# A change to a kernel

A Trainium2 kernel in Tile. Each change is traced through the code before it is run; then its result is given, and at the end why.

## The inputs

From the reference program:

~~~python
D_MODEL = 1024
BATCH = 1
SEQ = 256
DEPTH = 2
BLOCK = 128
EPS = 1e-6
ML_HEADS = 4
ML_HEAD_DIM = 128
ML_WIDTH = ML_HEADS * ML_HEAD_DIM
ML_CONV = 4
SG_GROUPS = 4
SG_GROUP_DIM = 128
SG_WIDTH = SG_GROUPS * SG_GROUP_DIM
FOX_HEADS = 4
FOX_HEAD_DIM = 128
FOX_WIDTH = FOX_HEADS * FOX_HEAD_DIM
DIFF_HEADS = 4
DIFF_QK_DIM = 64
DIFF_V_DIM = 128
DIFF_WIDTH = DIFF_HEADS * DIFF_V_DIM
ROPE_THETA = 500000.0
ROPE_DIMS = DIFF_QK_DIM // 4
D_FF = 2816
N_EXPERTS = 8
TOP_K = 2
D_FF_EXPERT = 3584
EVEN_SPLITS = (ML_WIDTH, ML_WIDTH, ML_WIDTH, ML_WIDTH, 2 * ML_HEADS, SG_WIDTH, SG_WIDTH)
ODD_SPLITS = (FOX_WIDTH, FOX_WIDTH, FOX_WIDTH, FOX_HEADS,
              DIFF_HEADS * 2 * DIFF_QK_DIM, DIFF_HEADS * 2 * DIFF_QK_DIM, DIFF_WIDTH)
EVEN_PROJ = sum(EVEN_SPLITS)
ODD_PROJ = sum(ODD_SPLITS)
kernel_name = "hybrid_mlstm_gmlp_fox_diff_moe"
~~~

The reference program's inputs, by name, type and shape:

~~~text
x: float32 [1, 256, 1024]
even_norm_mix: float32 [1, 1024]
even_w_in: float32 [1, 1024, 3080]
even_ml_conv_w: float32 [1, 4, 1024]
even_ml_conv_b: float32 [1, 1024]
even_ml_gate_b: float32 [1, 2, 4]
even_ml_norm_g: float32 [1, 512]
even_sg_norm_g: float32 [1, 512]
even_sg_w: float32 [1, 4, 128, 128]
even_sg_b: float32 [1, 4, 128]
even_w_out: float32 [1, 1024, 1024]
even_norm_ffn: float32 [1, 1024]
ffn_w_gate_up: float32 [1, 1024, 5632]
ffn_w_down: float32 [1, 2816, 1024]
odd_norm_mix: float32 [1, 1024]
odd_w_in: float32 [1, 1024, 3076]
odd_fox_f_b: float32 [1, 4]
odd_diff_lambda: float32 [1, 4, 64]
odd_diff_norm_g: float32 [1, 128]
odd_w_out: float32 [1, 1024, 1024]
odd_norm_ffn: float32 [1, 1024]
moe_w_router: float32 [1, 1024, 8]
moe_w_gate_up: float32 [1, 8, 1024, 7168]
moe_w_down: float32 [1, 8, 3584, 1024]
final_norm: float32 [1024]
~~~

## The kernel

This version passes the check below. Parts that the changes do not touch are left out, as marked.

~~~python
import math
from contextlib import ExitStack, contextmanager
import numpy as np
import concourse.bass as bass
import concourse.tile as tile
from concourse import mybir
from concourse._compat import with_exitstack
F32 = mybir.dt.float32
F32R = mybir.dt.float32r
BF16 = mybir.dt.bfloat16
I32 = mybir.dt.int32
AF = mybir.ActivationFunctionType
OP = mybir.AluOpType
AX = mybir.AxisListType
PSUM = bass.MemoryType.PSUM
D = 1024
S = 256
H = 4
EPS = 1e-6
DFF = 2816
NE = 8
# ... lines 22 to 32 stand in the diff
C_CONVW = 32
C_CONVB = 64
C_SGB = 72
C_MLG = 76
C_DNG = 80
C_GI = 81
C_GF = 82
C_FF = 83
C_COS = 84
C_SIN = 100
N_CONST = 116
@with_exitstack
def body(ctx: ExitStack, tc: tile.TileContext, x_in, cst_in, lam_in, sgg_in, sgw_in, eg_in, fg_in, wr_in, fin_in,
         ew_s, ew_t, ew_o, ff_gu, ff_d, ow_s, ow_t, ow_o, moe_gu, moe_d, out):
    nc = tc.nc
    PE, ACT, DVE, POOL, SP = nc.tensor, nc.scalar, nc.vector, nc.gpsimd, nc.sync
    const = ctx.enter_context(tc.tile_pool(name="const", bufs=1))
    main = ctx.enter_context(tc.tile_pool(name="main", bufs=1))
    hl_p = ctx.enter_context(tc.tile_pool(name="hl", bufs=HL_BUFS))
    raw_p = ctx.enter_context(tc.tile_pool(name="raw", bufs=1))
    pre_stack = ctx.enter_context(ExitStack())
    pre = pre_stack.enter_context(tc.tile_pool(name="pre", bufs=1, side="right"))
    ring = [(raw_p, f"raw{i}") for i in range(RAW_BUFS)]
    spare = [ring.pop() for _ in range(SPARE)]
    def more_slots(n):
        p = ctx.enter_context(tc.tile_pool(name=f"raw_{len(ring)}", bufs=1, reuse_waits="tile"))
        ring.extend((p, f"raw{len(ring)}") for _ in range(n))
    def take(shape, dt, keep=False):
        p, name = slot = ring.pop(0)
        if not keep:
            ring.append(slot)
        r = p.tile(shape, dt, name=name)
        return (r, slot) if keep else r
    def load(*srcs):
        r, slot = take([128, 1024], F32, keep=True)
        n = 1024 // len(srcs)
        for i, src in enumerate(srcs):
            SP.dma_start(r[:, i * n:(i + 1) * n], src)
        return r, slot
    def split(half, cuts=1):
        r, slot = half
        hi = hl_p.tile([128, 1024], F32R, name="whi")
        p, name = spare[0]
        lo = p.tile([128, 1024], F32R, name=name)
        ring.append(spare.pop(0))
        spare.append(slot)
        n = 1024 // cuts
        for i in range(0, 1024, n):
# ... lines 81 to 98 stand in the diff
                hi, lo, done = split(raw, cuts)
            n = 2048 // k
            for i in range(k // 2):
                tiles.append((hi[:, i * n:(i + 1) * n], lo[:, i * n:(i + 1) * n]))
        if log is not None:
            log.append(done)
        return tiles
    def mm3(o, a, b, first, last):
# ... lines 107 to 112 stand in the diff
        return pair[0][:, k, sl], pair[1][:, k, sl]
    TS = (slice(0, 128), slice(128, 256))
    NS = (slice(0, 512), slice(512, 1024))
    cst = const.tile([128, N_CONST], F32, name="cst")
    ACT.dma_start(cst, cst_in)
    x_sb, x_slots = zip(*(take([128, D], F32, keep=True) for _ in range(2)))
    w0 = []
    for n in range(2):
        for t in range(2):
            SP.dma_start(x_sb[t][:, NS[n]], x_in[:, t, NS[n]])
        w0.append(load(ew_s[0][n]))
# ... lines 124 to 126 left out
    POOL.memset(ident, 0.0)
    POOL.affine_select(ident, ident, pattern=[[-1, 128]], base=0, channel_multiplier=1,
                       compare_op=OP.not_equal, fill=1.0)
    ones = const.tile([128, 128], F32, name="ones")
    DVE.memset(ones, 1.0)
    mhalf = const.tile([128, 8], F32, name="mhalf")
    ACT.activation(mhalf, ones[:, :8], AF.Copy, scale=-0.5)
# ... lines 134 to 136 left out
    POOL.affine_select(sel, ones[:4, None, :128].to_broadcast([4, 4, 128]), pattern=[[-1, 4], [0, 128]], base=0,
                       channel_multiplier=1, compare_op=OP.is_equal, fill=0.0)
    def junk(n, pool=pre):
        return pool.tile([128, 512], BF16, name="junk")[:, :n]
    def rms_scale(pool, ss, n, name, w, gain=1.0):
        ms = pool.tile([128, w], F32, name=name + "_ms")
        DVE.tensor_scalar(ms, ss, 1.0 / n, EPS, op0=OP.mult, op1=OP.add)
        r = pool.tile([128, w], F32, name=name + "_r")
        POOL.tensor_tensor(r, ms, mhalf[:, :w], op=OP.pow)
        if gain != 1.0:
            r2 = pool.tile([128, w], F32, name=name + "_r2")
            DVE.tensor_scalar(r2, r, gain, None, op0=OP.mult)
            return r2
        return r
    def scale_split(p, g, dst, k0, t):
        f = pre.tile([128, 4, 128], F32, name="ssplit", bufs=2)
        scaled = DVE.tensor_mul(f, p, g[:, :, None].to_broadcast([128, 4, 128]))
        hi, lo = (d[:, k0:k0 + 4, TS[t]] for d in dst)
        return scaled, ACT.activation(hi, f, AF.Copy), DVE.tensor_sub(lo, f, hi.bitcast(F32))
    @contextmanager
    def behind(*instructions):
        with ExitStack() as st:
            for i in instructions:
                st.enter_context(tc.issue_after(i.ins))
            yield
    class Norm:
        def __init__(self, psum, idx):
            self.psum, self.idx, self.n = psum, idx, 0
            self.hT = (main.tile([128, 8, 256], F32R, name="hTh"), main.tile([128, 8, 256], F32R, name="hTl"))
            self.ss = pre.tile([128, 2, 2], F32, name="nss", bufs=2)
        def half(self, t, n, added=None, mm=None):
# ... lines 168 to 170 left out
        def turn(self, t, n):
            xs = x_sb[t][:, NS[n]]
            p = self.psum.tile([128, 4, 128], F32, name="wk")
            for k in range(4):
                transpose(p[:, k], xs[:, k * 128:(k + 1) * 128])
            c0 = C_NORM + 8 * self.idx + 4 * n
            self.last = scale_split(p, cst[:, c0:c0 + 4], self.hT, 4 * n, t)
            if (t, n) != (1, 0):
                self.square(t, n)
# ... lines 180 to 198 left out
    def split_T(psum, y, dst, k0, t, scale=None):
        p = psum.tile([128, 4, 128], F32, name="wk")
# ... lines 201 to 208 left out
    def proj_tok(hT, src0, src1, psum, t_outer=False):
        acc = [psum.tile([128, 512], F32, name="acc") for _ in range(2)]
        w = []
        for kg, src in enumerate((src0, src1)):
# ... lines 213 to 222 left out
    def proj_chan(hT, src, psum, tag="acc", mid=None, **kw):
        acc = [psum.tile([128, 256], F32, name=tag) for _ in range(2)]
# ... lines 225 to 232 left out
    def gate_weights(pool, raw, width, groups):
        hi, lo = (pool.tile([128, 8, width], F32R, name=n) for n in ("gwh", "gwl"))
# ... lines 235 to 240 left out
    def gate_proj(gw, hT, psum, mid=None):
        g = psum.tile([gw[0].shape[2], 256], F32, name="wk")
# ... lines 243 to 250 left out
        ACT.activation(az, az, AF.Exp, scale=-1.0)
        ACT.activation(az, az, AF.Ln, bias=1.0)
        lf = pool.tile([n, 256], F32, name="lsf")
        DVE.tensor_scalar(lf, z, bias, 0.0, op0=OP.add, op1=OP.min)
        DVE.tensor_sub(lf, lf, az)
        return lf
    def x_add(acc, t, n):
        xs = x_sb[t][:, NS[n]]
        return DVE.tensor_add(xs, acc, xs)
    def out_proj(yT, src, psum, done):
        acc = [[psum.tile([128, 512], F32, name="acc") for _ in range(2)] for _ in range(2)]
# ... lines 262 to 268 left out
        for t in range(2):
            for n in range(2):
                for k in range(4, 8):
                    mm = mm3(acc[t][n], cols(yT, k, TS[t]), (w[k][0][:, NS[n]], w[k][1][:, NS[n]]), False, k == 7)
                with behind(*wait):
                    added = x_add(acc[t][n], t, n)
                wait = done(t, n, added, mm) or ()
    def even_mixer(psum, pool, nm):
        hT = nm.hT
        qk = []
        for i in range(4):
            if i == 0:
                acc = proj_chan(hT, None, psum, after=nm.lasts, loaded=w0, cuts=2)
                nm.bcast()
            else:
                with behind(*nm.last):
                    acc = proj_chan(hT, ew_s[i], psum)
# ... lines 286 to 327 left out
        ACT.activation(fl_r, fl_r, AF.Exp, scale=-1.0)
        va = [pool.tile([128, 4, 129], F32, name=f"va{t}") for t in range(2)]
        acc = proj_tok(hT, ew_t[0], ew_t[1], psum)
        for t in range(2):
            DVE.memset(va[t][:, :, 128:129], 1.0)
            ACT.activation(va[t][:, :, 0:128], acc[t].rearrange("p (h d) -> p h d", h=4), AF.Copy,
                           scale=nm.r[:, t:t + 1])
        cp = psum.tile([128, 2, 3, 4], F32, name="wk")
# ... lines 336 to 345 left out
            mp = psum.tile([128, 4, 128], F32, name="wk")
# ... lines 347 to 354 left out
        kp = psum.tile([128, 4, 128], F32, name="wk")
# ... lines 356 to 361 left out
            c_ps = psum.tile([128, 2, 129], F32, name="wk")
# ... lines 363 to 368 left out
            sp = psum.tile([128, 4, 128], F32, name="wk")
# ... lines 370 to 375 left out
                n_ps = psum.tile([128, 2, 129], F32, name="wk")
# ... lines 377 to 382 left out
                    i_ps = psum.tile([128, 2, 129], F32, name="wk")
# ... lines 384 to 404 left out
        POOL.affine_select(sgm, sgm, pattern=[[0, 4], [1, 128]], base=0, channel_multiplier=-1,
                           compare_op=OP.is_ge, fill=0.0)
        sgg = pool.tile([128, 512], F32, name="sgg")
        SP.dma_start(sgg, sgg_in.to_broadcast([128, 512]))
        acc = proj_tok(hT, ew_t[2], ew_t[3], psum)
# ... lines 410 to 418 left out
            mp = psum.tile([128, 4, 128], F32, name="wk")
# ... lines 420 to 425 left out
        yT = (main.tile([128, 8, 256], F32R, name="yTh"), main.tile([128, 8, 256], F32R, name="yTl"))
        acc = proj_tok(hT, ew_t[4], ew_t[5], psum)
# ... lines 428 to 436 left out
        acc = proj_tok(hT, ew_t[6], ew_t[7], psum, t_outer=True)
# ... lines 438 to 444 left out
    def ffn(psum, pool, nm, done):
        hT = nm.hT
        acc = None
        NP = DFF // 256
        acts = {}
        def up(p):
            a = (pool.tile([128, 2, 256], F32R, name="ah", bufs=3), pool.tile([128, 2, 256], F32R, name="al", bufs=3))
            gu = []
# ... lines 453 to 456 left out
            for i in range(2):
                g, u = gu.pop(0) if gu else proj_chan(hT, ff_gu[2 * p + i], psum, "wk")
                gs = pool.tile([128, 256], F32, name="gs", bufs=2)
# ... lines 460 to 462 left out
                at = pool.tile([128, 256], F32, name="at", bufs=2)
# ... lines 464 to 468 left out
        def down(p):
            w = split_block(ff_d[p], 2)
            a = acts.pop(p)
            for k in range(2):
                for t in range(2):
                    for n in range(2):
                        mm3(acc[t][n], cols(a, k, TS[t]), (w[k][0][:, NS[n]], w[k][1][:, NS[n]]),
                            p == 0 and k == 0, False)
# ... lines 477 to 487 left out
        for p in range(NP):
            up(p)
            if p == 1:
                acc = [[psum.tile([128, 512], F32, name="acc") for _ in range(2)] for _ in range(2)]
# ... lines 492 to 494 left out
    def odd_mixer(psum, nm, release):
        hT = nm.hT
        stack = [ExitStack() for _ in range(3)]
        late, mid, pool = (st.enter_context(tc.tile_pool(name=n, bufs=1, side="right"))
# ... lines 499 to 504 left out
        after = [(nm.last[1], nm.added)]
# ... lines 506 to 508 left out
        for i in range(4):
            with behind(*(nm.last if i else ())):
                acc = proj_chan(hT, ow_s[i], psum, after=None if i else after)
# ... lines 512 to 523 left out
        left = pool.tile([36, 4, 256], F32, name="left")
# ... lines 525 to 548 left out
        def softmax_rows(lp, nk, n):
            lg = mid.tile([128, n, 256], F32, name="lg", bufs=3)
            mx = mid.tile([128, n], F32, name="mx", bufs=2)
            nm_ = mid.tile([128, n], F32, name="nm", bufs=2)
            sm = mid.tile([128, n], F32, name="sm", bufs=3)
# ... lines 554 to 563 left out
            p = psum.tile([128, 2, 128], F32, name="wk")
# ... lines 565 to 570 left out
        for t in range(2):
            nk = 128 * (t + 1)
            for hh in range(2):
                lp = psum.tile([128, 2, 256], F32, name="wk")
# ... lines 575 to 585 left out
        for i in range(2):
            acc = proj_tok(hT, ow_t[2 * i], ow_t[2 * i + 1], psum)
            d = mid.tile([128, 4, 256], F32, name=f"dT{i}")
            for t in range(2):
# ... lines 590 to 593 left out
                pr = mid.tile([128, 4, 8, 8], F32, name="pr", bufs=2)
# ... lines 595 to 600 left out
                p = psum.tile([128, 4, 128], F32, name="wk")
# ... lines 602 to 606 left out
        for t in range(2):
            nk = 128 * (t + 1)
            for hh in range(2):
                sm = []
                for j in range(2):
                    js = slice(64 * j, 64 * j + 64)
                    lp = psum.tile([128, 2, 256], F32, name="wk")
                    for i in range(2):
                        h = 2 * hh + i
                        PE.matmul(lp[:, i, :nk], dT[0][js, h, TS[t]], dT[1][js, h, :nk], start=True, stop=True)
                    sm.append(softmax_rows(lp, nk, 2))
                (pe0, rs0), (pe1, rs1) = sm
                r1 = mid.tile([128, 2], F32, name="r1", bufs=2)
                DVE.tensor_scalar(r1, rs1, nlam, None, op0=OP.mult)
                for i in range(2):
                    pd = pe0[:, i, :nk]
                    DVE.tensor_scalar(pd, pd, rs0[:, i:i + 1], None, op0=OP.mult)
                    DVE.scalar_tensor_tensor(pd, pe1[:, i, :nk], r1[:, i:i + 1], pd, op0=OP.mult, op1=OP.add)
# ... lines 625 to 627 left out
        yT = (main.tile([128, 8, 256], F32R, name="yTh"), main.tile([128, 8, 256], F32R, name="yTl"))
        def values(i, name, t_outer):
            acc = proj_tok(hT, ow_t[2 * i], ow_t[2 * i + 1], psum, t_outer)
            v = []
            for t in range(2):
                vt = late.tile([128, 4, 128], F32, name="val", bufs=3)
                ACT.activation(vt, acc[t].rearrange("p (h d) -> p h d", h=4), AF.Copy, scale=nm.r[:, t:t + 1])
                v.append(vt)
            return v
        def pv(P, v, t):
            o = psum.tile([128, 4, 128], F32, name="wk")
            for h in range(4):
                for b in range(t + 1):
                    PE.matmul(o[:, h], P[t, h][:, b], v[b][:, h], start=b == 0, stop=b == t)
            return o
        v = values(2, "fv", False)
        for t in range(2):
            o = pv(foxP, v, t)
            y = late.tile([128, 512], F32, name="t512", bufs=3)
            for hh in range(2):
                DVE.tensor_mul(y[:, hh * 256:(hh + 1) * 256].rearrange("p (h d) -> p h d", h=2), o[:, 2 * hh:2 * hh + 2],
                               foxR[t, hh][:, :, None].to_broadcast([128, 2, 128]))
            split_T(psum, y, yT, 0, t)
        v = values(3, "dv", True)
        for t in range(2):
            o = pv(dP, v, t)
            ss = late.tile([128, 4], F32, name="dss", bufs=2)
            for h in range(4):
                ACT.activation(junk(128), o[:, h], AF.Square, accum_out=ss[:, h:h + 1])
            r = rms_scale(late, ss, 128, "d", 4, 1.0 - LAMBDA_INIT)
            y = late.tile([128, 512], F32, name="t512", bufs=3)
            DVE.tensor_mul(y.rearrange("p (h d) -> p h d", h=4), o, r[:, :, None].to_broadcast([128, 4, 128]))
            split_T(psum, y, yT, 4, t, cst[:, C_DNG:C_DNG + 1].to_broadcast([128, 4]))
        stack[0].close()
        return yT
# ... lines 663 to 672 stand in the diff
            POOL.affine_select(self.tri, ones, pattern=[[1, 128]], base=0, channel_multiplier=-1,
                               compare_op=OP.is_gt, fill=0.0)
            self.hh = main.tile([128, 2, D], F32R, name="hTh")
            self.hl = main.tile([128, 2, D], F32R, name="hTl")
            self.gr = pool.tile([128, 2, 8, 2], F32, name="gr")
            self.selm = pool.tile([128, 2, 8], F32, name="selm")
            self.pos = pool.tile([128, 2, 8], F32, name="pos")
            self.ss = pool.tile([128, 2, 2], F32, name="rss")
            bank = psum.tile([128, 2, 128], F32, name="acc")
# ... lines 682 to 687 stand in the diff
                self.split(t, n)
                if n == 1:
                    with behind(self.split_done):
                        return self.rank(0),
            elif n == 0:
                self.position(0)
                self.oh = self.one_hot(0, 0)
                self.split(t, n)
                return self.marked,
            else:
                with behind(mm):
                    a = self.transposed(1, 0)
                turned = [self.copied[0]]
                self.early = [self.squared, added]
                with behind(*self.copied):
                    b = self.transposed(1, 1)
                turned += [self.copied[0]]
# ... lines 705 to 711 stand in the diff
                self.split(1, 1)
                with behind(self.split_done):
                    self.rank(1)
                with behind(last, filled):
                    last = self.busy(3)
                with behind(last):
# ... lines 718 to 725 stand in the diff
                i = PE.matmul(self.spare, ones, ones, start=True, stop=True)
            return i
        def transposed(self, t, n):
            p = self.psum.tile([128, 4, 128], F32, name="wk")
            for k in range(4):
                i = transpose(p[:, k], x_sb[t][:, 512 * n + k * 128:512 * n + (k + 1) * 128])
            xT = self.rt.tile([128, 4, 128], F32, name="xT", bufs=2)
            self.copied = [i, ACT.activation(xT, p, AF.Copy)]
            return xT
        def logits(self, t, n, xT):
            for k in range(4):
                i = PE.matmul(self.lp[t], xT[:, k], wr[:, 4 * n + k], start=n == 0 and k == 0,
                              stop=n == 1 and k == 3)
            return i
        def split(self, t, n):
            xs = x_sb[t][:, NS[n]]
            with behind(self.copied[1]):
# ... lines 743 to 761 stand in the diff
            last = PE.matmul(pp[:, t], self.tri, self.selm[:, t], start=True, stop=t == 0)
            if t:
# ... lines 764 to 784 stand in the diff
            lg, lr = rt.tile([128, 2, 8], F32, name="rl2"), self.lg
            for t in range(2):
                DVE.tensor_scalar(lg[:, t], lr[:, t], r[:, t:t + 1], None, op0=OP.mult)
            mx = rt.tile([128, 2], F32, name="rmx")
            DVE.reduce_max(mx, lg, axis=AX.X)
            DVE.tensor_sub(lg, lg, mx[:, :, None].to_broadcast([128, 2, 8]))
            ACT.activation(lg, lg, AF.Exp)
            DVE.tensor_mul(lg, lg, self.selm)
# ... lines 793 to 993 stand in the diff
        ss = pool.tile([128, 2, 2], F32, name="fss")
        ms = pool.tile([128, 2], F32, name="fms")
        r = pool.tile([128, 2], F32, name="fr")
        xf = [tmp[:, NS[t]] for t in range(2)]
        o = [pool.tile([128, 512], F32, name=n) for n in ("ah", "al")]
        for t in range(2):
            ACT.activation(junk, x_sb[t][:, NS[0]], AF.Square, accum_out=ss[:, t, 0:1])
            DVE.tensor_scalar(ms[:, t:t + 1], ss[:, t, 0:1], 1.0 / D, EPS, op0=OP.mult, op1=OP.add)
            POOL.tensor_mul(xf[t], x_sb[t][:, NS[0]], fbc[:, NS[0]])
        ACT.activation(junk, x_sb[0][:, NS[1]], AF.Square, accum_out=ss[:, 0, 1:2])
        x1 = x_sb[1][:, NS[1]]
        last = DVE.scalar_tensor_tensor(o[1], x1, 1.0, x1, op0=OP.mult, op1=OP.mult, accum_out=ss[:, 1, 1:2])
        for t in range(2):
            POOL.tensor_scalar(ms[:, t:t + 1], ss[:, t, 1:2], 1.0 / D, ms[:, t:t + 1], op0=OP.mult, op1=OP.add)
            POOL.tensor_tensor(r[:, t:t + 1], ms[:, t:t + 1], mhalf[:, 0:1], op=OP.pow)
        for t in range(2):
            rows = out[t * 128:(t + 1) * 128]
            ACT.activation(xf[t], xf[t], AF.Copy, scale=r[:, t:t + 1])
            ACT.dma_start(rows[:, NS[0]], xf[t])
            with behind(last):
                DVE.scalar_tensor_tensor(o[t], x_sb[t][:, NS[1]], r[:, t:t + 1], fbc[:, NS[1]], op0=OP.mult, op1=OP.mult)
            SP.dma_start(rows[:, NS[1]], o[t])
    def release(stage):
        more_slots(SLOTS[stage])
    with tc.tile_pool(name="psA", bufs=4, space=PSUM) as psum:
        nm = Norm(psum, 0)
        nm.lasts = []
        for n in range(2):
            for t in range(2):
                nm.turn(t, n)
            nm.lasts.append(nm.last)
        nm.square(1, 0)
        with behind(*nm.last):
            nm.scales()
        with tc.tile_pool(name="even", bufs=1, side="right") as pool:
            yT = even_mixer(psum, pool, nm)
        nm = Norm(psum, 1)
        out_proj(yT, ew_o, psum, nm.half)
        with tc.tile_pool(name="ffn", bufs=1, side="right") as pool:
            nm2 = Norm(psum, 2)
            ffn(psum, pool, nm, nm2.half)
        yT = odd_mixer(psum, nm2, release)
        pre_stack.close()
        moe = ctx.enter_context(tc.tile_pool(name="moe", bufs=1, side="right"))
        with tc.tile_pool(name="rt", bufs=1, side="right") as rt_p:
            with behind(*nm2.last):
                rt = Router(psum, moe, rt_p)
            release(2)
            out_proj(yT, ow_o, psum, rt.half)
    ring.extend(x_slots)
    psum = ctx.enter_context(tc.tile_pool(name="psB", bufs=1, space=PSUM, reuse_waits="tile"))
    class Ps:
        def tile(self, shape, dt, name):
            return psum.tile(shape, dt, name=name, bufs={"tr": 2, "gu": 4}.get(name, 1))
# ... lines 1048 to 1058 stand in the diff
    return w.reshape(2, 2, 2, 128, n, 512).transpose(4, 0, 1, 3, 2, 5).reshape(2 * n, 2, 128, 1024)
def _k8(w):
    n = w.shape[1] // 256
    return w.reshape(2, 4, 128, n, 256).transpose(3, 0, 2, 1, 4).reshape(n, 2, 128, 1024)
def _k2(w):
    return w.reshape(w.shape[0] // 256, 2, 128, 1024)
def _lay(i):
    f = np.float32
    a = {}
    a["x"] = i["x"].reshape(2, 128, D).transpose(1, 0, 2)
    cst = np.zeros((128, N_CONST), f)
# ... lines 1070 to 1080 left out
    ang = np.arange(S, dtype=f)[:, None] * inv[None, :]
# ... lines 1082 to 1101 left out
    a["moe_gu"] = i["moe_w_gate_up"][0].reshape(NE, 2, 2, 2, 128, 2, NJ, 512).transpose(
        0, 6, 5, 1, 2, 4, 3, 7).reshape(NE, NJ, 2, 2, 2, 128, 1024)
    a["moe_d"] = i["moe_w_down"][0].reshape(NE, 14, 2, 128, 1024)
    return a
def kernel(**inputs):
# ... lines 1107 to 1112 left out
    for name, a in _lay({k: np.asarray(v) for k, v in inputs.items()}).items():
        a = np.ascontiguousarray(a)
        arrays[f"in_{name}_dram"] = a
        args.append(nc.dram_tensor(f"in_{name}_dram", a.shape, _mybir.dt.from_np(a.dtype), kind="ExternalInput").ap())
    args.append(nc.dram_tensor("out_0_dram", (S, D), _mybir.dt.from_np(np.dtype("float32")),
# ... lines 1118 to 1122 left out
~~~

## The check

Each version is built for the chip and then run in the instruction-level simulator with its race detector on. The run must end, and the outputs must be finite and agree with the reference within bounds. A version can fail by a data race, a semaphore race, a deadlock, NaN or inf, wrong values, a read of memory that it has not written, or a refusal by the build. The simulator fills memory that was never written with NaN and refuses most reads of bytes that still belong to an earlier tile. Tile gives a tile its slot at its first write; tiles of one tag take their slots in the order in which the code first writes them, while other ready work may be reordered; a deadlock over slots is found when the kernel is built. The race detector takes semaphore waits and drains, with what follows from them, as order. Queue order serves between TensorE's matmuls and transposes, except in the row-tile case below; on another engine it does not order a compute instruction's write after an earlier compute instruction's read, whatever the distance. It also counts as data races, when nothing orders them, two engines on one PSUM bank and 32-partition quadrant, reads included; two matmuls from different row tiles of one tiling mode into one bank and quadrant; and two Pool instructions in which different Q7 cores both read or both write the same 16 partitions, the cores being counted from each operand's start partition. A wait on an engine's compute instruction covers its earlier compute instructions. Most reads of SBUF or PSUM bytes last written under another tensor's name are refused, padding included.

## Change 1, to the kernel above

~~~diff
--- before.py
+++ after.py
@@ -22,11 +22,12 @@
 DFE = 3584
 NJ = DFE // 512
 CAP = 128
+NARROW = 64
 NEG = -1.0e30
 HL_BUFS = 6
 RAW_BUFS = 16
 SPARE = 2
-SLOTS = (6, 6, 7)
+SLOTS = (6, 6, 6)
 LOOKAHEAD = 2
 LAMBDA_INIT = 0.8 - 0.6 * math.exp(-0.3 * 1)
 C_NORM = 0
@@ -81,18 +82,15 @@
             done = (ACT.activation(hi[:, i:i + n], r[:, i:i + n], AF.Copy),
                     DVE.tensor_sub(lo[:, i:i + n], r[:, i:i + n], hi[:, i:i + n].bitcast(F32)))
         return hi, lo, done
-    def split_cols(srcs):
-        raws = [[load(*(src[k, :, NS[n]] for k in range(2))) for src in srcs] for n in range(2)]
+    def whole_block(src, k):
         tiles = []
-        for half in raws:
-            tiles.append([])
-            for raw in half:
-                hi, lo, done = split(raw, 2)
-                tiles[-1] += [(hi[:, NS[k]], lo[:, NS[k]]) for k in range(2)]
-        return tiles, done
+        for h in range(2):
+            r = take([128, 1024], F32)
+            SP.dma_start(r, src[h])
+            n = 2048 // k
+            tiles += [r[:, i * n:(i + 1) * n] for i in range(k // 2)]
+        return tiles
     def split_block(src, k, after=None, loaded=None, cuts=1, log=None):
-        if k == 0:
-            return split_cols(src)
         tiles = []
         for h, raw in enumerate(loaded or [load(src[h]) for h in range(2)]):
             with behind(*(after[h] if after else ())):
@@ -107,6 +105,8 @@
         PE.matmul(o, a[0], b[0], start=first, stop=False)
         PE.matmul(o, a[0], b[1], start=False, stop=False)
         return PE.matmul(o, a[1], b[0], start=False, stop=last)
+    def mm64(o, half, a, b, first, last):
+        return PE.matmul(o[64 * half:64 * half + 64], a, b, start=first, stop=last)
     def transpose(o, i, n=128):
         return PE.transpose(o, i, ident[:n, :n])
     def cols(pair, k, sl):
@@ -663,10 +663,10 @@
     class Router:
         def __init__(self, psum, pool, rt):
             self.psum, self.pool, self.rt, self.n = psum, pool, rt, 0
-            self.slots = pool.tile([128, 128], F32, name="slots")
-            self.number_slots(0)
+            self.slots = pool.tile([128, 2, 128], F32, name="slots")
+            self.number_slots(0, 0)
             DVE.tensor_mul(wr, wr, cst[:, C_NORM + 24:C_NORM + 32, None].to_broadcast([128, 8, 8]))
-            self.low = rt.tile([128, 8, 8], F32, name="low")
+            self.low = pool.tile([128, 8, 8], F32, name="low")
             POOL.affine_select(self.low, ones[:, None, :8].to_broadcast([128, 8, 8]), pattern=[[1, 8], [-1, 8]],
                                base=0, channel_multiplier=0, compare_op=OP.is_gt, fill=0.0)
             self.tri = rt.tile([128, 128], F32, name="tri")
@@ -682,6 +682,11 @@
             self.spare, lp = bank[:, 1], bank[:, 0].rearrange("p (a b) -> p a b", b=8)
             self.lp, self.pp = [lp[:, t] for t in range(2)], lp[:, 2:4]
             self.lg = pool.tile([128, 2, 8], F32, name="rlg")
+            self.iota = pool.tile([128, 8], F32, name="iota")
+            POOL.iota(self.iota, pattern=[[1, 8]], base=0, channel_multiplier=0, allow_small_or_imprecise_dtypes=True)
+            self.places = pool.tile([128, 8], F32, name="places")
+            POOL.iota(self.places, pattern=[[1, 4], [4, 2]], base=0, channel_multiplier=0,
+                      allow_small_or_imprecise_dtypes=True)
         def half(self, t, n, added, mm):
             if t == 0:
                 self.logits(t, n, self.transposed(t, n))
@@ -705,7 +710,7 @@
                 with behind(*self.copied):
                     self.logits(1, 0, a)
                     last = self.logits(1, 1, b)
-                self.xp = [self.psum.tile([128, 256], F32, name=n) for n in ["wk"] * 4 + ["acc"] * 3]
+                self.xp = [self.psum.tile([128, 128], F32, name=n) for n in ["wk"] * 4 + ["acc"] * 3]
                 for k, p in enumerate(self.xp):
                     with behind(turned[k >= 3]):
                         filled = self.gather(k, p, self.oh, 0)
@@ -718,8 +723,11 @@
                     last = self.position(1)
                 with behind(last):
                     self.busy(1)
-        def number_slots(self, half):
-            POOL.iota(self.slots, pattern=[[1, 128]], base=128 * half, channel_multiplier=0,
+        def number_slots(self, wide, narrow):
+            POOL.iota(self.slots[:, 0], pattern=[[1, 128]], base=wide, channel_multiplier=0,
+                      allow_small_or_imprecise_dtypes=True)
+            pattern = [[1, 128]] if narrow else [[0, 2], [1, NARROW]]
+            POOL.iota(self.slots[:, 1], pattern=pattern, base=narrow, channel_multiplier=0,
                       allow_small_or_imprecise_dtypes=True)
         def busy(self, n):
             for _ in range(n):
@@ -743,19 +751,21 @@
                 ACT.activation(self.hh[:, t, NS[n]], xs, AF.Copy)
                 self.squared = ACT.activation(junk(512, self.rt), xs, AF.Square, accum_out=self.ss[:, n, t:t + 1])
             self.split_done = DVE.tensor_sub(self.hl[:, t, NS[n]], xs, self.hh[:, t, NS[n]].bitcast(F32))
-        def rank(self, t):
-            rt, lg = self.rt, self.lg[:, t]
-            DVE.tensor_copy(lg, self.lp[t])
-            other = lg[:, None, :].to_broadcast([128, 8, 8])
-            own = lg[:, :, None].to_broadcast([128, 8, 8])
-            gt = rt.tile([128, 8, 8], F32, name="gt", bufs=2)
-            eq = rt.tile([128, 8, 8], F32, name="eq", bufs=2)
+        def ranked(self, pool, out, v):
+            other = v[:, None, :].to_broadcast([128, 8, 8])
+            own = v[:, :, None].to_broadcast([128, 8, 8])
+            gt = pool.tile([128, 8, 8], F32, name="gt", bufs=2)
+            eq = pool.tile([128, 8, 8], F32, name="eq", bufs=2)
             DVE.tensor_tensor(eq, other, own, op=OP.is_equal)
             DVE.tensor_tensor(gt, other, own, op=OP.is_gt)
             DVE.tensor_mul(eq, eq, self.low)
             DVE.tensor_add(gt, gt, eq)
+            DVE.reduce_sum(out, gt, axis=AX.X)
+        def rank(self, t):
+            rt, lg = self.rt, self.lg[:, t]
+            DVE.tensor_copy(lg, self.lp[t])
             rank = rt.tile([128, 8], F32, name="rank", bufs=2)
-            DVE.reduce_sum(rank, gt, axis=AX.X)
+            self.ranked(rt, rank, lg)
             return DVE.tensor_scalar(self.selm[:, t], rank, 1.5, None, op0=OP.is_lt)
         def position(self, t):
             pp = self.pp
@@ -764,21 +774,20 @@
                 last = PE.matmul(pp[:, t], ones[:, :128], self.selm[:, 0], start=False, stop=True)
             DVE.tensor_copy(self.pos[:, t], pp[:, t])
             return last
-        def one_hot(self, ep, t, oh=None):
+        def one_hot(self, i, t, oh=None):
             if oh is None:
-                oh = self.pool.tile([128, 2, 2, 128], F32R, name="oh")
-            for i in range(2):
-                e = 2 * ep + i
-                self.marked = DVE.tensor_scalar(oh[:, t, i], self.slots, self.pos[:, t, e:e + 1],
-                                                self.selm[:, t, e:e + 1], op0=OP.is_equal, op1=OP.mult)
+                oh = self.pool.tile([128, 2, 128], F32R, name="oh", bufs=2)
+            pos, selm = (self.pos, self.selm) if i == 0 else (self.pos_p, self.selm_p)
+            self.marked = DVE.tensor_scalar(oh[:, t], self.slots[:, i % 2], pos[:, t, i:i + 1],
+                                            selm[:, t, i:i + 1], op0=OP.is_equal, op1=OP.mult)
             return oh
         def gather(self, k, p, oh, t):
             for src in (self.hh, self.hl):
-                i = PE.matmul(p, src[:, t, k * 128:(k + 1) * 128], oh[:, t].rearrange("p a b -> p (a b)"),
+                i = PE.matmul(p, src[:, t, k * 128:(k + 1) * 128], oh[:, t, :p.shape[-1]],
                               start=t == 0 and src is self.hh, stop=t == 1 and src is self.hl)
             return i
         def gates(self):
-            rt, gr = self.pool, self.gr
+            rt = self.pool
             s = rt.tile([128, 2], F32, name="rsum")
             DVE.tensor_add(s, self.ss[:, 0], self.ss[:, 1])
             r = rms_scale(rt, s, D, "r", 2)
@@ -793,201 +802,264 @@
             sm = rt.tile([128, 2], F32, name="rsm")
             DVE.reduce_sum(sm, lg, axis=AX.X)
             DVE.reciprocal(sm, sm)
-            DVE.tensor_mul(gr[:, :, :, 0], lg, sm[:, :, None].to_broadcast([128, 2, 8]))
-            DVE.tensor_copy(gr[:, :, :, 1], r[:, :, None].to_broadcast([128, 2, 8]))
-            cm = rt.tile([128, 9], F32, name="cm")
-            DVE.tensor_add(cm[:, :8], self.pos[:, 1], self.selm[:, 1])
-            DVE.reduce_max(cm[:, 8:], cm[:, :8], axis=AX.X)
-            self.cnt = rt.tile([128, 1], I32, name="cnt")
-            DVE.tensor_copy(self.cnt, cm[:, 8:])
-    def experts(psum, pool, rt, half, first=False):
+            DVE.tensor_mul(lg, lg, sm[:, :, None].to_broadcast([128, 2, 8]))
+            DVE.tensor_copy(self.gr[:, :, 0, 0], lg[:, :, 0])
+            DVE.tensor_copy(self.gr[:, :, :, 1], r[:, :, None].to_broadcast([128, 2, 8]))
+            self.gate = lg
+        def order(self, psum):
+            pool = self.pool
+            p = psum.tile([128, 8], F32, name="tr")
+            for t in range(2):
+                PE.matmul(p, ones, self.selm[:, t], start=t == 0, stop=t == 1)
+            n = pool.tile([128, 2, 8], F32, name="count")
+            DVE.tensor_copy(n[:, 0], p)
+            DVE.tensor_copy(n[:, 1], p)
+            DVE.memset(n[:, 1, 0:1], 4.0 * S)
+            rank = pool.tile([128, 8], F32, name="erank")
+            self.ranked(pool, rank, n[:, 1])
+            over = pool.tile([128, 8], F32, name="over")
+            DVE.tensor_scalar(over, rank, 3.5, float(CAP - NARROW), op0=OP.is_gt, op1=OP.mult)
+            DVE.tensor_add(over, over, n[:, 0])
+            most = pool.tile([128, 1], F32, name="most")
+            DVE.reduce_max(most, over, axis=AX.X)
+            self.full = pool.tile([128, 1], I32, name="full")
+            DVE.tensor_copy(self.full, most)
+            has = pool.tile([128, 8, 8], F32, name="has")
+            DVE.tensor_tensor(has, rank[:, None, :].to_broadcast([128, 8, 8]),
+                              self.places[:, :, None].to_broadcast([128, 8, 8]), op=OP.is_equal)
+            pr = pool.tile([128, 8, 8], F32, name="gt", bufs=2)
+            DVE.tensor_mul(pr, has, self.iota[:, None, :].to_broadcast([128, 8, 8]))
+            idf = pool.tile([128, 8], F32, name="idf")
+            DVE.reduce_sum(idf, pr, axis=AX.X)
+            self.ids = pool.tile([128, 8], I32, name="ids")
+            DVE.tensor_copy(self.ids, idf)
+            self.pos_p = pool.tile([128, 2, 8], F32, name="pos_p")
+            self.selm_p = pool.tile([128, 2, 8], F32, name="selm_p")
+            for src, dst in ((self.pos, self.pos_p), (self.selm, self.selm_p), (self.gate, self.gr[:, :, :, 0])):
+                for t in range(2):
+                    pr = pool.tile([128, 8, 8], F32, name="gt", bufs=2)
+                    DVE.tensor_mul(pr, has, src[:, t, None, :].to_broadcast([128, 8, 8]))
+                    DVE.reduce_sum(dst[:, t], pr, axis=AX.X)
+    def experts(psum, pool, rt, first=False):
         nonlocal x_sb
-        X, OH, G, ACTS, Y = {}, {}, {}, {}, {}
-        steps = [(e, j) for e in range(NE) for j in range(NJ)]
+        OH, G, X, ACTS, Y = {}, {}, {}, {}, {}
+        narrow = [first and i % 2 == 1 for i in range(NE)]
+        steps = [(i, j) for i in range(NE) for j in range(NJ)]
+        ids = {0: 0}
         blocks = []
-        for i in range(len(steps) + 1):
-            if i < len(steps):
-                blocks += [(moe_gu[steps[i] + (gu, kg)], 4) for gu in range(2) for kg in range(2)]
-            if i:
-                e, j = steps[i - 1]
-                blocks += [(moe_d[e, 2 * j + b], 2) for b in range(2)]
-        blocks[-2:] = [([src for src, _ in blocks[-2:]], 0)]
+        for s in range(len(steps) + 1):
+            if s < len(steps):
+                i, j = steps[s]
+                order = [(gu, kg) for gu in range(2) for kg in range(2)]
+                if narrow[i]:
+                    order = [(gu, kg) for kg in range(2) for gu in range(2)]
+                blocks += [(i, moe_gu, (j, gu, kg), 4) for gu, kg in order]
+            if s:
+                i, j = steps[s - 1]
+                blocks += [(i, moe_d, (2 * j + b,), 2) for b in range(2)]
         ready, log, used = [], [], []
         def after_split(n):
             i = len(used) + n - 1
             return behind(*(log[i] if 0 <= i < len(log) else ()))
+        def prepare(**kw):
+            i, weights, at, k = blocks.pop(0)
+            if i not in ids:
+                ids[i] = nc.values_load(rt.ids[0:1, i:i + 1], engines=(SP.engine,), min_val=0, max_val=NE - 1)
+            src = weights[(ids[i],) + at]
+            if narrow[i]:
+                log.append(())
+                ready.append(whole_block(src, k))
+            else:
+                ready.append(split_block(src, k, log=log, **kw))
         def run_ahead():
             while blocks and len(ready) <= LOOKAHEAD:
-                ready.append(split_block(*blocks.pop(0), log=log, cuts=1 + (len(blocks) < 3)))
+                prepare()
         def next_block():
             run_ahead()
             used.append(0)
             return ready.pop(0)
-        def one_hot(ep, start=0):
+        def one_hot(i, start=0):
             for t in range(start, 2):
-                OH[ep] = rt.one_hot(ep, t, rt.oh if t else None)
-                rt.oh = OH[ep]
-        def gather(ep, begun=()):
-            xt = [main.tile([128, 8, 256], F32R, name=n) for n in ("yTh", "yTl")]
-            ps = {}
+                OH[i] = rt.one_hot(i, t, rt.oh if t else None)
+                rt.oh = OH[i]
+        def gather(i, begun=()):
+            n = NARROW if narrow[i] else 128
+            if narrow[i]:
+                xt = [pool.tile([128, 8, n], F32, name="xw")]
+            else:
+                xt = [main.tile([128, 8, n], F32R, name=name) for name in ("yTh", "yTl")]
             for k in range(8):
                 if k < len(begun):
-                    ps[k] = begun[k]
-                elif k not in ps:
-                    p = psum.tile([128, 2, 256], F32, name="gu" if ep == 0 and k in (2, 4) else "tr")
-                    ps[k], ps[k + 1] = p[:, 0], p[:, 1]
+                    p = begun[k]
+                else:
+                    if k % 4 == 0 or k == len(begun):
+                        bank = psum.tile([128, 4, n], F32, name="tr")
+                    p = bank[:, k % 4]
                 for t in range(1 if k < len(begun) else 0, 2):
-                    rt.gather(k, ps[k], OH[ep], t)
+                    rt.gather(k, p, OH[i], t)
                 g = cst[:, C_NORM + 24 + k:C_NORM + 25 + k]
-                ACT.activation(xt[0][:, k], ps[k], AF.Copy, scale=g)
-                last = DVE.scalar_tensor_tensor(xt[1][:, k], ps[k], g, xt[0][:, k].bitcast(F32),
-                                                op0=OP.mult, op1=OP.subtract)
-            X[ep] = xt
+                last = ACT.activation(xt[0][:, k], p, AF.Copy, scale=g)
+                if not narrow[i]:
+                    last = DVE.scalar_tensor_tensor(xt[1][:, k], p, g, xt[0][:, k].bitcast(F32),
+                                                    op0=OP.mult, op1=OP.subtract)
+            X[i] = xt
             return last
-        def slot_scales(ep):
-            p = psum.tile([128, 2, 2], F32, name="tr")
-            g = pool.tile([128, 2, 2], F32, name="gs", bufs=2)
-            for i in range(2):
-                for t in range(2):
-                    PE.matmul(p[:, i], OH[ep][:, t, i].bitcast(F32), rt.gr[:, t, 2 * ep + i], start=t == 0, stop=t == 1)
-            DVE.tensor_copy(g, p)
-            for i in range(2):
-                G[2 * ep + i] = g[:, i]
-        def back(ep):
-            oh = OH.pop(ep)
-            p = psum.tile([128, 2, 2, 128], F32, name="tr")
-            for i in range(2):
-                for t in range(2):
-                    transpose(p[:, i, t], oh[:, t, i].bitcast(F32))
-            ACT.activation(rt.ot, p, AF.Copy)
-        def gate_up(e, j):
-            xt = X[e // 2]
-            es = TS[e % 2]
-            ps = []
-            for gu in range(2):
+        def slot_scales(i):
+            p = psum.tile([128, 2], F32, name="tr")
+            G[i] = pool.tile([128, 2], F32, name="gs", bufs=2)
+            for t in range(2):
+                PE.matmul(p, OH[i][:, t].bitcast(F32), rt.gr[:, t, i], start=t == 0, stop=t == 1)
+            DVE.tensor_copy(G[i], p)
+        def back(i):
+            oh = OH.pop(i)
+            p = psum.tile([128, 2, 128], F32, name="tr")
+            for t in range(2):
+                transpose(p[:, t], oh[:, t].bitcast(F32))
+            ACT.activation(rt.ot[:, i % 2], p, AF.Copy)
+        def gate_up(i, j):
+            xt, ps = X[i], []
+            if narrow[i]:
+                p = psum.tile([128, 512], F32, name="gu")
+                ps.append(p)
+                for kg in range(2):
+                    w = [next_block(), next_block()]
+                    for k in range(4):
+                        kk = kg * 4 + k
+                        for gu in range(2):
+                            mm64(p, gu, xt[0][:, kk], w[gu][k], kk == 0, kk == 7)
+            for gu in range(0 if narrow[i] else 2):
                 p = psum.tile([128, 512], F32, name="gu")
                 for kg in range(2):
                     w = next_block()
                     for k in range(4):
                         kk = kg * 4 + k
-                        mm3(p, cols(xt, kk, es), w[k], kk == 0, kk == 7)
+                        mm3(p, cols(xt, kk, slice(0, 128)), w[k], kk == 0, kk == 7)
                     if (gu, kg) == (0, 0):
                         for f in late:
                             f()
                         late.clear()
                 ps.append(p)
-            if (e, j) == (0, 0):
-                late.append(lambda: (slot_scales(0), activate(e, j, ps), turn(e, j)))
+            if (i, j) == (0, 0):
+                late.append(lambda: (slot_scales(0), activate(i, j, ps), turn(i, j)))
             else:
-                if e % 2 == 0 and j == 0:
-                    slot_scales(e // 2)
-                activate(e, j, ps)
-        def activate(e, j, ps):
-            r = G[e][:, 1:2]
+                if j == 0:
+                    slot_scales(i)
+                activate(i, j, ps)
+        def activate(i, j, ps):
+            r = G[i][:, 1:2]
             at = pool.tile([128, 512], F32, name="at")
-            with after_split(0):
-                ACT.activation(at, ps[0], AF.Silu, scale=r)
-            with after_split(1):
-                DVE.scalar_tensor_tensor(at, ps[1], r, at, op0=OP.mult, op1=OP.mult)
-            ACTS[e, j] = at
+            if narrow[i]:
+                p, lower, upper = ps[0], slice(0, NARROW), slice(NARROW, 128)
+                with after_split(0):
+                    ACT.activation(at[upper], p[lower], AF.Silu, scale=r[lower])
+                with after_split(1):
+                    DVE.scalar_tensor_tensor(at[lower], p[upper], r[upper], at[upper], op0=OP.mult, op1=OP.mult)
+            else:
+                with after_split(0):
+                    ACT.activation(at, ps[0], AF.Silu, scale=r)
+                with after_split(1):
+                    DVE.scalar_tensor_tensor(at, ps[1], r, at, op0=OP.mult, op1=OP.mult)
+            ACTS[i, j] = at
         late = []
-        def turn(e, j):
-            at = ACTS[e, j]
-            tp = psum.tile([128, 4, 128], F32, name="tr")
+        def turn(i, j):
+            at = ACTS[i, j]
+            n = NARROW if narrow[i] else 128
+            tp = psum.tile([128, 4, n], F32, name="tr")
             for k in range(4):
-                transpose(tp[:, k], at[:, k * 128:(k + 1) * 128])
-            if (e, j) == steps[-1]:
-                a = take([128, 2, 4, 128], F32R)
-                a = [a[:, 0], a[:, 1]]
+                transpose(tp[:, k], at[:n, k * 128:(k + 1) * 128], n)
+            if narrow[i]:
+                a = [pool.tile([128, 4, n], F32, name="aw")]
+                with after_split(1):
+                    ACT.activation(a[0], tp, AF.Copy)
             else:
-                a = [pool.tile([128, 4, 128], F32R, name=n) for n in ("ah", "al")]
-            with after_split(1):
-                ACT.activation(a[0], tp, AF.Copy)
-                DVE.tensor_sub(a[1], tp, a[0].bitcast(F32))
-            ACTS[e, j] = a
-        def down(e, j):
+                a = [pool.tile([128, 4, n], F32R, name=name) for name in ("ah", "al")]
+                with after_split(1):
+                    ACT.activation(a[0], tp, AF.Copy)
+                    DVE.tensor_sub(a[1], tp, a[0].bitcast(F32))
+            ACTS[i, j] = a
+        def down(i, j):
             if j == 0:
-                Y[e] = [psum.tile([128, 512], F32, name=f"dn{n}") for n in range(2)]
-            a = ACTS.pop((e, j))
+                Y[i] = [psum.tile([128, 512], F32, name=f"dn{n}") for n in range(1 if narrow[i] else 2)]
+            a = ACTS.pop((i, j))
             last = j == NJ - 1
-            if (e, j) == steps[-1]:
-                w, done = next_block()
-                y = []
-                for n in range(2):
-                    for k in range(4):
-                        mm = mm3(Y[e][n], cols(a, k, slice(0, 128)), w[n][k], False, k == 3)
-                    with behind(*done):
-                        y.append(gated(e, n))
-                with behind(mm):
-                    scatter(e, 0, y[0])
-                scatter(e, 1, y[1])
-                return
             for b in range(2):
                 w = next_block()
                 order = [(k, n) for k in range(2) for n in range(2)]
-                if last and b == 1:
+                if last and b == 1 and not narrow[i]:
                     order = [(k, n) for n in range(2) for k in range(2)]
                 for k, n in order:
-                    mm3(Y[e][n], cols(a, 2 * b + k, slice(0, 128)), (w[k][0][:, NS[n]], w[k][1][:, NS[n]]),
-                        j == 0 and b == 0 and k == 0, last and b == 1 and k == 1)
-            if last:
+                    start, stop = j == 0 and b == 0 and k == 0, last and b == 1 and k == 1
+                    if narrow[i]:
+                        mm64(Y[i][0], n, a[0][:, 2 * b + k], w[k][:, NS[n]], start, stop)
+                    else:
+                        mm3(Y[i][n], cols(a, 2 * b + k, slice(0, 128)), (w[k][0][:, NS[n]], w[k][1][:, NS[n]]),
+                            start, stop)
+            if last and narrow[i]:
+                scatter_narrow(i)
+            elif last:
                 for n in range(2):
-                    scatter(e, n, gated(e, n))
-        def gated(e, n):
-            if e == NE - 1:
-                y = take([128, 2, 512], F32R)
-                y = y[:, 0], y[:, 1]
-            else:
-                y = [pool.tile([128, 4, 128], F32R, name=i).rearrange("p k n -> p (k n)") for i in ("ah", "al")]
-            g = G[e][:, 0:1]
-            ACT.activation(y[0], Y[e][n], AF.Copy, scale=g)
-            DVE.scalar_tensor_tensor(y[1], Y[e][n], g, y[0].bitcast(F32), op0=OP.mult, op1=OP.subtract)
+                    scatter(i, n, gated(i, n))
+        def gated(i, n):
+            y = [pool.tile([128, 4, 128], F32R, name=name).rearrange("p k n -> p (k n)") for name in ("ah", "al")]
+            g = G[i][:, 0:1]
+            ACT.activation(y[0], Y[i][n], AF.Copy, scale=g)
+            DVE.scalar_tensor_tensor(y[1], Y[i][n], g, y[0].bitcast(F32), op0=OP.mult, op1=OP.subtract)
             return y
-        def scatter(e, n, y):
+        def scatter(i, n, y):
             for t in range(2):
-                p = psum.tile([128, 512], F32, name="gu" if e == NE - 1 else "tr")
-                PE.matmul(p, rt.ot[:, e % 2, t], y[0], start=True, stop=False)
-                PE.matmul(p, rt.ot[:, e % 2, t], y[1], start=False, stop=True)
+                p = psum.tile([128, 512], F32, name="tr")
+                PE.matmul(p, rt.ot[:, i % 2, t], y[0], start=True, stop=False)
+                PE.matmul(p, rt.ot[:, i % 2, t], y[1], start=False, stop=True)
                 x_add(p, t, n)
+        def scatter_narrow(i):
+            y = pool.tile([128, 512], F32, name="yw")
+            ACT.activation(y, Y[i][0], AF.Copy, scale=G[i][:, 0:1])
+            ot = rt.ot[:, i % 2].bitcast(F32)
+            for t in range(2):
+                ps = [psum.tile([128, 512], F32, name="gu" if i == NE - 1 else "tr") for _ in range(2)]
+                for n in range(2):
+                    rows = slice(64 * n, 64 * n + 64)
+                    PE.matmul(ps[n], ot[rows, t], y[rows], start=True, stop=True)
+                for n in range(2):
+                    x_add(ps[n], t, n)
         prev = None
         if first:
-            ready.append(split_block(*blocks.pop(0), after=((), rt.early), log=log))
+            prepare(after=((), rt.early))
         else:
-            rt.number_slots(half)
-            ready.append(split_block(*blocks.pop(0), log=log))
+            rt.number_slots(CAP, NARROW)
+            prepare()
         one_hot(0, 1 if first else 0)
         last = gather(0, rt.xp if first else ())
         if first:
-            ready.append(split_block(*blocks.pop(0), after=([rt.marked], [last]), log=log))
+            prepare(after=([rt.marked], [last]))
             with behind(last):
                 rt.gates()
+                rt.order(psum)
                 run_ahead()
-        for e in range(NE):
+        for i in range(NE):
             for j in range(NJ):
-                gate_up(e, j)
-                if (e, j) == (0, NJ - 2) and first:
+                gate_up(i, j)
+                if (i, j) == (0, NJ - 2) and first:
                     rt.ot = take([128, 2, 2, 128], F32R, keep=True)[0]
                     x_sb = [take([128, D], F32, keep=True)[0] for _ in range(2)]
                     for t in range(2):
                         for n in range(2):
                             DVE.tensor_add(x_sb[t][:, NS[n]], rt.hh[:, t, NS[n]].bitcast(F32),
                                            rt.hl[:, t, NS[n]].bitcast(F32))
-                if e == NE - 1 and j == NJ - 2 and first:
+                if i == NE - 1 and j == NJ - 2 and first:
                     fin.extend(take([128, D], F32, keep=True)[0] for _ in range(2))
                     tc.keep_in_program_order(SP.dma_start(fin[0], fin_in.to_broadcast([128, D])))
-                if e % 2 == 0 and j == NJ - 2:
-                    back(e // 2)
-                if e % 2 == 1 and j == NJ - 3 and e + 1 < NE:
-                    one_hot((e + 1) // 2)
-                if e % 2 == 1 and j == NJ - 1 and e + 1 < NE:
-                    gather((e + 1) // 2)
+                if j == NJ - 2:
+                    back(i)
+                if j == NJ - 3 and i + 1 < NE:
+                    one_hot(i + 1)
+                if j == NJ - 1 and i + 1 < NE:
+                    gather(i + 1)
                 if prev is not None:
-                    if (e, j) == steps[-1]:
-                        turn(e, j)
                     down(*prev)
-                if (e, j) not in (steps[0], steps[-1]):
-                    turn(e, j)
-                prev = (e, j)
+                if (i, j) != steps[0]:
+                    turn(i, j)
+                prev = (i, j)
         down(*prev)
     def final_norm(psum, pool, fbc, tmp):
         junk = psum.tile([128, 512], F32, name="gu")
@@ -1048,11 +1120,11 @@
     ex = ctx.enter_context(tc.tile_pool(name="ex", bufs=1, side="right"))
     fin = []
     ps = Ps()
-    experts(ps, ex, rt, 0, True)
+    experts(ps, ex, rt, True)
     final_norm(ps, ex, *fin)
-    n_max = nc.values_load(rt.cnt[127:128, 0:1], min_val=0, max_val=S)
-    with tc.If(n_max > CAP):
-        experts(ps, ex, rt, 1)
+    fullest = nc.values_load(rt.full[0:1, 0:1], min_val=0, max_val=S + CAP)
+    with tc.If(fullest > CAP):
+        experts(ps, ex, rt)
         final_norm(ps, ex, *fin)
 def _k4(w):
     n = w.shape[1] // 512
~~~

### Trace

1. Hunks in order.
- `NARROW = 64`; `SLOTS[2]` 7 to 6, one raw slot fewer.
- `whole_block` replaces `split_cols`: F32 weights DMAed into ring slots, unsplit.
- The `k == 0` branch leaves `split_block`.
- `mm64`: matmul into PSUM partitions 0-63 or 64-127.
- `slots` becomes [128,2,128]; `low` moves to `moe`.
- New `iota`, `places`.
- `xp` tiles become [128,128].
- `number_slots(wide, narrow)` writes both planes.
- `ranked` is factored out of `rank`.
- `oh` becomes [128,2,128], bufs=2, one per expert.
- `gates` keeps the gate in `lg`; `order` permutes experts; `experts` runs odd positions 64 wide, with register-indexed weights.
- The `If` reads `rt.full`.

2. Does the block order match its use? For step s the list holds four gate/up blocks, then two down blocks of step s-1. The loop calls `gate_up(i, j)`, then `down(*prev)`. Narrow order is (gu0,kg0),(gu1,kg0),(gu0,kg1),(gu1,kg1), and `w = [next_block(), next_block()]` per kg indexes `w[gu]`. The final entry holds down blocks 12 and 13 of position 7, read by the closing `down(*prev)`. `whole_block` with k=4 gives four 512-wide views and with k=2 two 1024-wide views, the same as `split_block`. Consistent.

3. Is `rt.ids` written before `values_load`? Position 0 uses `ids = {0: 0}`. The first position-1 block comes at s=7, long after `rt.order(psum)`. `DVE.memset(n[:, 1, 0:1], 4.0 * S)` puts 1024 on expert 0, above any count, so it ranks 0. `places` is [0,4,1,5,2,6,3,7]: odd positions hold ranks 4-7, which is where `over` adds 64. Whether the builder accepts the register in a DRAM index is not printed.

4. Do the fixed ids survive the second pass? `gr[:, :, 0, 0]` is written in `gates` and rewritten with the same value in `order`. In the `If`, `number_slots(128, 64)` gives even positions slots 128-255 and odd positions 64-191, 128 wide. An odd position has at most 512/5 = 102 tokens, since four experts rank above rank 4. All are covered. If the branch runs, the fixed ids stay valid.

5. Two accumulation groups in one bank. `mm64(p, gu, ..., kk == 0, kk == 7)` starts gate on quadrants 0-1 and up on quadrants 2-3 of one "gu" bank. The Trainium skill, "PSUM — Partial Sum Buffer", says a start flag clears bits only over the quadrants written, and that column tiles may share a bank on disjoint partitions. Both operands start at partition 0 with K=128, so there is one row tile. The same holds for `Y[i][0]` in `down`. Each half accumulates independently.

6. Narrow `activate`. ACT reads `p[0:64]` with `r[lower]` and writes `at[64:128]`. DVE then reads `p[upper]`, `r[upper]` and `at[upper]` and writes `at[lower]`. The Trainium skill, "VectorE: DVE Perf Modes", says the back end refuses differing start partitions among SBUF inputs, pointer scalar included. Here both SBUF inputs start at 64, and there is one PSUM input. ACT's input and scale both start at 0. The skill does not say whether an output may start at another partition on ACT; this remains a build risk. DVE waits on ACT through `at[upper]`, so the bank is not shared in time.

7. Is `r[upper]` right? With `narrow=0` the pattern `[[0, 2], [1, NARROW]]` gives 0..63 twice, so `oh` columns s and s+64 are equal. `slot_scales` then yields G rows 64-127 equal to rows 0-63. `back` likewise duplicates `ot` rows. In `scatter_narrow`, `y[64:128]` holds output columns 512-1023 for slots 0-63, scaled by the duplicated gate, and `ot[64:128, t]` maps them back. Values match.

8. Row tiles in `scatter_narrow`. Matmuls use rows 0-63 into `ps[0]` and rows 64-127 into `ps[1]`, two live tiles and so two banks. At t=1 with "tr" bufs=2, the new tiles take slots freed by `x_add` at t=0. Could a row-0 matmul land in the bank the row-64 matmul wrote? Only after the DVE read of that bank, which waited on that matmul, so semaphores order it. For i=7 the four "gu" slots serve, each released after its DVE reader.

9. Is `rt.ot` overwritten early? `back(i)` at j=5 writes plane i%2. The scatter of i-2 ran at (i-1, 0), and that of i runs at (i+1, 0), before `back(i+2)`. In order.

10. Single-buffer tags. `gather(i+1)` runs after `gate_up(i, 6)`. Narrow goes to "xw" and wide to yTh/yTl, and the previous holder's last reader is already issued. "at": `activate(i,j)` follows `turn(prev)`, which read the old tile. For (0,0), `late` runs activate and turn inside `gate_up(0,1)` before `activate(0,1)`. "ah"/"al": at (1,0), `down(0,6)` consumes its tiles, then `gated` takes them, and `turn(1,0)` uses "aw". At (2,0) `turn` takes "ah" after `scatter_narrow`. "oh" has 2 slots: `one_hot(i+1)` at j=4 coexists with OH[i] until `back(i)` at j=5. "gs": G[i] is read in `down(i,6)` at (i+1,0), G[i+2] comes later. No cycle appears.

11. `gather` banks. First pass: k=7 equals `len(begun)`, so `bank` is created and `bank[:, 3]` is written, then read. Otherwise there are two "tr" tiles, [128,4,128] being exactly 2 KiB. Each k's group finishes before the next start flag. ACT and DVE on one bank are chained through `xt[0]`, and PE against readers is serialized by Tile's bank tracking. PSUM total: tr 2, gu 4, dn 2, equal to 8.

12. Ring size. 16-2+6+6+6+2 = 34 if both earlier releases run (lines left out); kept takes remove 3, later 2. A narrow kg holds two blocks plus three ahead, 10 slots, far below 29. A wide-to-narrow boundary changes slot names only through `spare`, and every take writes before reading.

13. Pools. `ranked(pool, ...)` in `order` uses `moe`, and `low` now lives there, so nothing reads the closed `rt`. "gt" with bufs=2: `gt`, then `pr` tiles, each consumed before the second next. New SBUF per partition: xw 2 KiB, yw 2 KiB, aw 1 KiB, about 2 KiB of small tiles and 0.5 KiB of slots, against 4 KiB freed. The full total cannot be formed from the printed lines.

14. Pool neighbours and the removed tail. The new iotas all start at partition 0, so each core keeps its own partitions. The removed last-step branch took its `behind` edges with it. `turn(7,6)` now precedes the closing `down`. fp32 matmuls replace the three-term split at no loss of accuracy.

15. Forecast. No certain fault follows from the printed lines. The riskiest new access is the cross-partition `activate`, closed for values by `pattern = ... [[0, 2], [1, NARROW]]` and for the partition rule by `r[upper], at[upper]`. What remains is a possible build refusal for space or the shifted ACT output. A pass is expected.

Verdict before the run: it passes the check (chance of passing: 72 in 100).

### Result

The version was refused by the build.

~~~text
ValueError: Not enough space for pool "ex" with 11.15625 kb per partition, max_allocated=0 in MemoryType.SB. There was 8.59375 kb per partition left
  Pool allocated at kernel.py:1120
  line 1192, in kernel: body(tc, *args)
~~~

## Trying a fix

The build finds 8.59375 KiB per partition free for pool "ex", which asks for 11.15625, so 2.5625 are missing. The printed tiles give that sum: "at", "ah", "al", "xw" and "yw" take 2 KiB each, "aw" 1 KiB, and two "gs" buffers with "fss", "fms" and "fr" 32 bytes each, 160 in all. The change adds "xw", "aw" and "yw", 5 KiB, and frees one 4 KiB ring slot, part of which the larger tiles in "moe" use up. A repair must drop at least 2.5625 KiB. In a narrow position "ah" and "al" stand idle: the preceding wide position's last scatters come before `turn(i, 0)`, and `scatter_narrow` comes before the next wide `turn`. Giving "aw" the tag "ah" and "yw" the tag "al" saves 3 KiB and leaves the ring alone.

~~~diff
--- before.py
+++ after.py
@@ -969,5 +969,5 @@
                 transpose(tp[:, k], at[:n, k * 128:(k + 1) * 128], n)
             if narrow[i]:
-                a = [pool.tile([128, 4, n], F32, name="aw")]
+                a = [pool.tile([128, 4, n], F32, name="ah")]
                 with after_split(1):
                     ACT.activation(a[0], tp, AF.Copy)
@@ -1013,5 +1013,5 @@
                 x_add(p, t, n)
         def scatter_narrow(i):
-            y = pool.tile([128, 512], F32, name="yw")
+            y = pool.tile([128, 512], F32, name="al")
             ACT.activation(y, Y[i][0], AF.Copy, scale=G[i][:, 0:1])
             ot = rt.ot[:, i % 2].bitcast(F32)
~~~

Pool "ex" falls to 8.15625 KiB, under the 8.59375 available. The shared tags are rewritten only after `down` and the scatters in code order, and each new tile is written whole before it is read; `final_norm` already places F32 tiles under both tags, so no slot cycle appears. The risk lies in what the refusal hid: the register-held DRAM index, registers kept for eight ids, and the ScalarE output shifted to partition 64. Chance of passing: 77 in 100.

The patched version passed the check.

The run confirms that the renamed tags fit and that the shifted ScalarE output and the register index build; the patched version was not run on a chip. The patch cures the fault for the check and gives up only separate slots: later tiles of those tags must wait. The forecast's "registers kept for eight ids" is false: `ids = {0: 0}` leaves seven to load per pass. Neither rename was tested alone.

## Why change 1 failed

A pool holds one slot set per tag and must fit in what the pools still open leave. Before the change `ex` was 5 KiB smaller: without the three narrow tags it came to 6304 B. The change added about 2400 B to `moe` as well, so the 4096 B given back could not pay for both. By the same arithmetic either rename alone, not run, leaves 10400 B or 9376 B, still over the 8800 B available.

On a chip. The build refuses this version, so no program exists and nothing reaches a chip.

The trace in hindsight. Step 13 listed about 7.5 KiB of growth against 4 KiB freed, then stopped: "The full total cannot be formed from the printed lines." A lower bound could be formed.

Step 12 had already assumed the earlier releases. On that basis the pools live at `ex` include 34 raw slots (136 KiB), six `hl` slots (24 KiB) and `hTh`, `hTl`, `yTh`, `yTl` (32 KiB), which make 192 KiB. `moe` adds about 5.5 KiB, the printed `cst`, `ones` and `mhalf` about 1 KiB, and `ex` 11.16 KiB. The total is about 209.7 KiB.

The Trainium skill, "SBUF — State Buffer", gives about 208 KiB usable per partition after the descriptor scratch. The total was over before any unprinted tile. Step 15 named space only as a residual risk, and its forecast of a pass was wrong.

Two other steps miscounted, with no bearing on the refusal. Step 4's bound of 102 tokens is false: `DVE.memset(n[:, 1, 0:1], 4.0 * S)` ranks expert 0 first whatever its real count, so only three experts are sure to hold at least as many tokens as the one at rank 4. The bound is 512/4 = 128, which slots 0-191 still cover. Step 12's 34 is the number of raw slots with the two `spare` ones; the ring itself holds 32, and 27 after the kept takes. A narrow kg also holds two blocks plus two ahead, 8 slots, not 10.

The shifted `activate`, which steps 6 and 15 doubted, stands unchanged in the patched version and passed.

To carry over. When a change adds pool tags to a kernel whose weight ring fills SBUF, sum the pools live at the last allocation as a lower bound and compare it with the usable 208 KiB or so per partition. One slot given back does not show that the new tags fit.
